# A change to a kernel

A Trainium2 kernel in raw Bass. Each change is traced through the code before it is run; then its result is given, and at the end why.

## The inputs

From the reference program:

~~~python
D_MODEL = 1024
BATCH = 1
SEQ = 1024
DEPTH = 2
CTX_LEN = 256
GRID_W = 64
N_MIXERS = 2
NA_HEADS = 16
NA_HEAD_DIM = D_MODEL // NA_HEADS
NA_WIN_ROWS = 8
NA_WIN_COLS = 16
DIFF_HEADS = 8
DIFF_HEAD_DIM = D_MODEL // (2 * DIFF_HEADS)
ROPE_THETA = 10000.0
Q_BLOCK = 128
N_EXPERTS = 16
N_GROUPS = 4
EXPERTS_PER_GROUP = N_EXPERTS // N_GROUPS
TOP_K = 2
D_EXPERT = 1024
N_MOD = 6
NORM_EPS = 1e-6
N_NA_LAYERS = (DEPTH + 1) // 2
N_DIFF_LAYERS = DEPTH // 2
kernel_name = "hybrid_natten_diffattn_grouped_moe_dit"
_drawn_inputs = setup_inputs
def setup_inputs(seed: int = 0) -> dict:
    key = jax.random.key(seed)
    ks = jax.random.split(key, 19)
    d = D_MODEL
    inv = d ** -0.5
    def normal(k, shape, std):
        return jax.random.normal(k, shape, jnp.float32) * std
    return {
        "x": normal(ks[0], (BATCH, SEQ, d), 1.0),
        "c": normal(ks[1], (BATCH, d), 1.0),
        "ctx": normal(ks[2], (BATCH, CTX_LEN, d), 1.0),
        "c_ctx": normal(ks[3], (d,), 1.0),
        "mod_w": normal(ks[4], (DEPTH, d, N_MOD * d), 0.5 * inv),
        "mod_b": normal(ks[5], (DEPTH, N_MOD * d), 0.02),
        "norm_mix": 1.0 + normal(ks[6], (DEPTH, d), 0.02),
        "norm_ffn": 1.0 + normal(ks[7], (DEPTH, d), 0.02),
        "w_qkv": normal(ks[8], (DEPTH, d, 3 * d), inv),
        "w_o": normal(ks[9], (DEPTH, d, d), inv),
        "na_rpb": normal(ks[10], (N_NA_LAYERS, NA_HEADS, 2 * NA_WIN_ROWS - 1, 2 * NA_WIN_COLS - 1), 0.1),
        "diff_lambda": normal(ks[11], (N_DIFF_LAYERS, 4, DIFF_HEAD_DIM), 0.1),
        "diff_subln": 1.0 + normal(ks[12], (N_DIFF_LAYERS, 2 * DIFF_HEAD_DIM), 0.02),
        "router_w": normal(ks[13], (d, N_EXPERTS), inv),
        "router_b": normal(ks[14], (N_EXPERTS,), 0.01),
        "expert_w_gate": normal(ks[15], (DEPTH, N_EXPERTS, d, D_EXPERT), inv),
        "expert_w_up": normal(ks[16], (DEPTH, N_EXPERTS, d, D_EXPERT), inv),
        "expert_w_down": normal(ks[17], (DEPTH, N_EXPERTS, D_EXPERT, d), D_EXPERT ** -0.5),
        "final_norm": 1.0 + normal(ks[18], (d,), 0.02),
    }
def setup_inputs(seed=0):
    import zlib
    import numpy as np
    out = dict(_drawn_inputs(seed))
    spreads = {}
    factors = {'norm_mix': 3.398, 'na_rpb': 4.908, 'diff_subln': 8.0, 'final_norm': 2.908}
    for name, (base, spread) in spreads.items():
        noise = np.random.default_rng([zlib.crc32(name.encode()), seed]).standard_normal(out[name].shape)
        drawn = base * np.exp(spread * noise) if base else spread * noise
        out[name] = jnp.asarray(drawn.astype(out[name].dtype))
    for name, factor in factors.items():
        out[name] = (out[name] * factor).astype(out[name].dtype)
    return out
~~~

## The kernel

This version passes the check below. Parts that the changes do not touch are left out, as marked.

~~~python
# ... lines 1 to 5 stand in the diff
F32 = mybir.dt.float32
I32 = mybir.dt.int32
ACT = mybir.ActivationFunctionType
ALU = mybir.AluOpType
AX = mybir.AxisListType
P = 128
D = 1024
KD = D // P
SEQ, CTX = 1024, 256
LT, CT = SEQ // P, CTX // P
NT = LT + CT
NTOK = SEQ + CTX
GRID_W = 64
HALF = 512
NMOD = 6
NE, NG, EPG = 16, 4, 4
# ... lines 22 to 29 left out
NEAR = 3 * P
DROWS = 2 * GRID_H - 1
TILES = (NT, LT)
ROOMS = ((144, 320, 296, 232, 200, 160, 152, 144, 144, 144, 136, 128, 128, 128, 128),
# ... lines 34 to 42 stand in the diff
RESTS = tuple(2 * TILES[l] * P // REST[l] + NE for l in range(2))
SLOTS = tuple(SLOT0[l][FIXED] + (RESTS[l] + 1) * P for l in range(2))
NBLOCKS = tuple(n // P for n in SLOTS)
ROOM_MAX = max(max(r) for r in ROOMS)
ROOM0 = max(r[0] for r in ITEMS)
LAM_INIT = 0.8 - 0.6 * math.exp(-0.3 * (2 - 1))
C_ID, C_TRI, C_ONE, C_PERM = 0, 128, 256, 384
# ... lines 50 to 61 left out
def shape_constants():
# ... lines 63 to 86 left out
    c[:, C_RANK:] = np.concatenate([(*o, FIXED) for o in RANKS])
# ... lines 88 to 91 left out
                          (t % GRID_W).astype(np.float32)[:, None] * freq], axis=-1)
    cos, sin = np.cos(ang).T, np.sin(ang).T
# ... lines 94 to 99 stand in the diff
    def then(self, ins):
        ins.then_inc(self.sem, 1)
        self.n += 1
        self.eng.wait_ge(self.sem, self.base + self.n)
# ... lines 104 to 111 left out
def build(nc, a):
    out = a["out"]
    dram = lambda name, shape, dt=F32: nc.dram_tensor(name, shape, dt, kind="Internal").ap()
    mods = dram("mods", [2, 2, NMOD * D])
    toep = dram("toep", [3, BLOCK_W, 16 * DROWS, BLOCK_W])
    h_dram = dram("h_rows", [NTOK, D])
    x_rows = dram("x_rows", [SEQ, D])
    slot_pairs = dram("slot_pairs", [SEQ, 2], I32)
# ... lines 120 to 134 left out
    with top:
# ... lines 136 to 141 left out
        table = sb(top, "table", [P, 64], I32)
# ... lines 143 to 145 left out
        ident = con[:, C_ID:C_ID + P]
# ... lines 147 to 152 left out
        UNIT = 4 * HALF
# ... lines 154 to 229 left out
        EARLY = (("q", 0, 512), ("k", 0, 512), ("q", 512, 512), ("k", 512, 512))
# ... lines 231 to 240 left out
        def mix_norm(l, source, hT, wq, w_in):
            T = NT
            with ExitStack() as c:
                junk = sb(c, "junk", [P, D])
                diag = sb(c, "rstd_diagonal", [P, 2, P])
                s_ss, s_rstd, s_sc, s_x, s_tr, s_eva, s_evd = (sem(c, n) for n in (
# ... lines 247 to 250 left out
                else:
                    YR = 5
# ... lines 253 to 259 left out
                at = lambda u, lag: 0 <= u - lag < T
# ... lines 261 to 347 left out
                def _(pool):
                    def gather(t):
                        if t >= YR:
                            pool.wait_ge(s_x, t - YR + 1)
                        for i in range(2):
                            nc.gpsimd.indirect_dma_start(out=y[:, t % YR, i, :], out_offset=None, in_=ys,
                                                         in_offset=bass.IndirectOffsetOnAxis(slots[:, t, i:i + 1], 0)).then_inc(s_in[t % YR], 16)
# ... lines 355 to 365 left out
        def ffn_norm(l, rw, oT, wo, wo_in, wq):
            T = TILES[l]
            PAIRS = T // 2
            HK = KD // 2
            streams = 2 if T > LT else 1
            with ExitStack() as c:
# ... lines 372 to 387 left out
                s_rows, s_y, s_g, s_x, s_ss, s_rstd, s_sc, s_h, s_tr, s_eva, s_evd, s_rt, s_lp, s_rw, s_ps = (sem(c, n) for n in (
# ... lines 389 to 391 left out
                s_st = [sem(c, f"h_stored{n}") for n in range(2)]
# ... lines 393 to 675 left out
        def neighbourhood(hT, oT, wo_in, wq, w_in):
            with ExitStack() as c:
# ... lines 678 to 688 left out
                T_INT, T_EDGE, T_ALL = 0, NEAR + CTX, 2 * (NEAR + CTX)
# ... lines 690 to 694 left out
                NPIECE, RING = 4 * len(UNITS), 3
# ... lines 696 to 719 left out
                NS = len(order)
                N_INT, N_LAT = 6, LT
# ... lines 722 to 1209 left out
        def differential(hT, oT, wo_in, wq, w_in):
            with ExitStack() as c:
# ... lines 1212 to 1250 left out
                NM, NQK, NROT, NC = len(chunks), 5, 4, 6
                NV = 4
                SIDE = 2 * P
                ahead = (*EARLY, ("k", 1024, 256), ("v", 0, 4), ("v", 8, 2), ("v", 4, 4))
# ... lines 1255 to 1260 left out
                rounds = ((0, 4), (4, 8), (8, NT))
# ... lines 1262 to 1318 left out
                def _(pe):
# ... lines 1320 to 1393 left out
                    def group(g, par, first=False, last=False):
                        for t in range(LT):
                            final = last and t == LT - 1
# ... lines 1397 to 1535 left out
                def _(dve):
# ... lines 1537 to 1571 left out
                    def maxima(g, t, which=(0, 1, 2)):
                        at = (g * LT + t) * NC
# ... lines 1574 to 1652 left out
        def load_piece(sp, l, ring, p_in, e, q):
            part = lambda n: a[n].rearrange("l e d f -> (l e d) f")[bass.ds((e + l * NE) * D, D), :].rearrange("(k p) f -> p k f", p=P)
            if q < 4:
                sp.dma_start(ring[:, q, :, 0:256], part("expert_w_gate")[:, :, q * 256:(q + 1) * 256]).then_inc(p_in[q], 16)
                sp.dma_start(ring[:, q, :, 256:512], part("expert_w_up")[:, :, q * 256:(q + 1) * 256]).then_inc(p_in[q], 16)
            else:
                sp.dma_start(ring[:, q], part("expert_w_down")[:, :, (q - 4) * HALF:(q - 3) * HALF]).then_inc(p_in[q], 16)
        def experts(l, ring, p_in, token, gate, xg, s_xg):
# ... lines 1661 to 1687 stand in the diff
                own = sb(c, "item_gate", [P, 2, 1])
                xT = sb(c, "item_xT", [P, KD, CM])
# ... lines 1690 to 1693 left out
                s_ix, s_own, s_part, s_xt, s_xT, s_gu, s_sg, s_a, s_y, s_yT, s_yt, s_yr, s_st, s_go = (sem(c, n) for n in (
# ... lines 1695 to 1700 left out
                if l == 1:
                    at_z = rows[:, 2, HALF:HALF + 4]
                    at_zi = slots[:, LT:NT, :].rearrange("p t i -> p (t i)")
                    flat = lambda q, r: ring[:, q, :, :].rearrange("p k f -> p (k f)")[:, r * D:(r + 1) * D]
                    pair = ((x[:, LT, :], x[:, LT + 1, :]), (yr[:, 1, :], yr[:, 2, :]), (xg[:, 1, :], xg[:, 2, :]),
                            (flat(0, 0), flat(0, 1)), (flat(0, 2), flat(0, 3)), (flat(1, 0), flat(1, 1)), (flat(1, 2), flat(1, 3)),
                            (flat(2, 0), flat(2, 1)))
                    freed = (0, 0, 0, 2, 2, 4, 4, 6)
                    zrow, zjunk = flat(2, 2), flat(2, 3)
                    zpair = (flat(3, 0), flat(3, 1))
# ... lines 1711 to 1719 stand in the diff
                W = T * NE
                NB_ALL = NBLOCKS[l]
                B0, C0 = len(blocks(0)), room(0)
                work = ring[:, 4:6, :, :].rearrange("p q k f -> p (q k f)")
# ... lines 1724 to 1734 left out
                key, rank, room_of, slot0, jump, order = (r(n, NE) for n in ("key", "rank", "room", "slot0", "jump", "order"))
# ... lines 1736 to 1758 left out
                xtb = lambda r, head=False: bank(r % 4 if head else (0, 1, 6, 7)[r % 4])
# ... lines 1760 to 1762 left out
                def _(dve):
# ... lines 1764 to 1827 left out
                    total = bank(7, 256, 256 + NE)
# ... lines 1829 to 1891 left out
                    def item_tables():
                        ch.then(v.tensor_scalar(nitem[:, :], src[:, NE - 1:NE], float(F), None, ALU.add))
                        i3 = cmpt[:, :].rearrange("p (i e) -> p i e", e=NE)
                        ch.then(v.tensor_tensor(i3, bc(con[:, C_IOTA:C_HALF].unsqueeze(2), [P, 64, NE]), bc(src[:, :].unsqueeze(1), [P, 64, NE]), ALU.is_ge))
                        ch.then(v.tensor_reduce(tab[:, :], i3, AX.X, ALU.add))
                        ch.then(v.tensor_copy(table[:, 0:F], order[:, 0:F]))
# ... lines 1898 to 1904 stand in the diff
                        dve.wait_ge(s_xg, 16 * B0)
                        v.tensor_copy(token[:, B0:], TOK[:, B0:]).then_inc(s_idx, 1)
# ... lines 1907 to 1914 left out
                    def take_x(j):
                        m = per_round(j)
                        for r in range(KD // m):
                            dve.wait_ge(s_xt, turned(j) + r + 5)
# ... lines 1919 to 1925 stand in the diff
                        for b, (r0, r1) in enumerate(blocks(j)):
                            r = r1 - r0
                            nc.vector.tensor_scalar(yr[0:r, b, :], rows[0:r, 0, :], gates(j, b, 0, r), None, ALU.mult).then_inc(s_part, 1)
                            dve.wait_ge(s_part, halves(j) + 2 * b + 1)
                            nc.vector.scalar_tensor_tensor(out=yr[0:r, b, :], in0=rows[0:r, 1, :], scalar=gates(j, b, 1, r), in1=yr[0:r, b, :],
                                                           op0=ALU.mult, op1=ALU.add).then_inc(s_part, 1)
                    def gated(j, h, b, r0, r1):
# ... lines 1933 to 1965 left out
                    def last_tokens():
                        ch = Steps(dve, s_zc)
                        v = nc.vector
                        own_token = token[:, LASTB:LASTB + 1]
                        ch.then(v.tensor_scalar(at_zi[:, 0:1], own_token, 3, None, ALU.logical_shift_right))
                        ch.then(v.tensor_scalar(at_zi[:, 1:2], own_token, 7, None, ALU.logical_shift_right))
                        ch.then(v.tensor_copy(at_z[:, 0:1], own_token))
                        ch.then(v.tensor_copy(at_z[:, 1:3], at_zi[:, 0:2]))
                        ch.then(v.scalar_tensor_tensor(out=at_z[:, 3:4], in0=at_z[:, 1:2], scalar=float(GRID_W - BLOCK_W), in1=at_z[:, 0:1],
                                                       op0=ALU.mult, op1=ALU.add))
# ... lines 1976 to 1991 stand in the diff
                            nc.vector.tensor_tensor(pair[t][0], pair[t][0], pair[t][1], ALU.add).then_inc(s_sum, 1)
                            dve.wait_ge(s_sum, t + 1)
                            nc.vector.tensor_tensor(x[:, t, :], x[:, t, :], pair[t][0], ALU.add).then_inc(s_x, 1)
                        def scaled(t):
                            if t == 0:
                                dve.wait_ge(s_nr, 16)
                            dve.wait_ge(s_x, t + 1)
                            dve.wait_ge(s_rs, 2 * t + 2)
# ... lines 2000 to 2007 stand in the diff
                        for b in range(6):
# ... lines 2009 to 2030 left out
                        for h in range(2):
                            cols = slice(h * HALF, (h + 1) * HALF)
                            dve.wait_ge(s_my, h + 1)
                            nc.vector.tensor_tensor(zrow[:, cols], zrow[:, cols], bank(6 + h), ALU.add).then_inc(s_zz, 1)
                        dve.wait_ge(s_zz, 2)
                        dve.wait_ge(s_zss, 1)
                        dve.wait_ge(s_rs, 2 * LT + 2)
                        nc.vector.scalar_tensor_tensor(out=zrow, in0=zrow, scalar=rstd[:, LT:LT + 1], in1=final_row,
                                                       op0=ALU.mult, op1=ALU.mult).then_inc(s_zo, 1)
                    def item(j):
# ... lines 2041 to 2047 stand in the diff
                            if isinstance(j, int) and j == 0:
                                if b == 0:
                                    marked(0)
                                    item_tables()
                                elif b == 1:
                                    marked(1)
                                elif b == 5:
                                    tables()
# ... lines 2056 to 2066 stand in the diff
                        if l == 0:
                            mixed_rows(j)
                        for h in range(2):
                            if by_rows(j):
                                dve.wait_ge(s_y, j * 8 + 4 * h + 12)
                            else:
                                dve.wait_ge(s_yt, yrows(j) + h + 1)
                            for b, (r0, r1) in enumerate(blocks(j)):
                                m = gated(j, h, b, r0, r1)
                            m.then_inc(s_yr, 1)
                    if l == 1:
# ... lines 2078 to 2090 stand in the diff
                    for v in range(2 - l):
                        sp.dma_start(rows[:, v, :], mods[l, v, 5 * D:6 * D].partition_broadcast(P)).then_inc(s_tok, 16)
                    for q in range(4):
                        if q == 2:
                            sp.wait_ge(s_xg, 16 * B0)
                        load_piece(sp, l, ring, p_in, 0, q)
# ... lines 2097 to 2106 left out
                    with sp.Fori(1, n) as i:
                        e = sp.value_load(table[0:1, bass.ds(i, 1)], min_val=0, max_val=NE - 1)
                        for q in range(6):
                            if q < 4:
                                sp.wait_ge(s_gu, i * 8 + 2 * q + 2)
                            else:
                                sp.wait_ge(s_y, i * 8 + 4 * (q - 4) + 4)
                            load_piece(sp, l, ring, p_in, e, q)
# ... lines 2115 to 2134 stand in the diff
                        pool.wait_ge(s_ix, j - F)
                        index = idx
                    pool.sem_inc(s_go, 1)
                    for n, (r0, r1) in enumerate(blocks(j)):
                        nc.gpsimd.indirect_dma_start(out=xg[0:r1 - r0, n, :], out_offset=None, in_=h_dram,
                                                     in_offset=bass.IndirectOffsetOnAxis(index[0:r1 - r0, n:n + 1], 0)).then_inc(s_xg, 16)
                    pool.wait_ge(s_xg, moved(j + 1))
                @block.gpsimd
                def _(pool):
                    pool.wait_ge(s_idx0, B0)
                    for b, (r0, r1) in enumerate(blocks(0)):
                        nc.gpsimd.indirect_dma_start(out=xg[0:r1 - r0, b, :], out_offset=None, in_=h_dram,
                                                     in_offset=bass.IndirectOffsetOnAxis(token[0:r1 - r0, b:b + 1], 0)).then_inc(s_xg, 16)
                    pool.sem_inc(s_xt, 4)
                    pool.wait_ge(s_idx, 1)
                    for j in range(1, F + 1):
                        gather(pool, j)
                        if l == 1 and j == 1:
                            pool.dma_start(final_row, a["final_norm"].partition_broadcast(P)).then_inc(s_nr, 16)
                            pool.wait_ge(s_zero, 1)
                            pool.dma_start(ys[SLOT0[l][F]:SLOT0[l][F] + P, :], yr[:, 2, :]).then_inc(s_zs, 16)
                        if l == 1 and j == 3:
# ... lines 2157 to 2179 stand in the diff
                                                             in_offset=bass.IndirectOffsetOnAxis(slots[:, t, i:i + 1], 0)).then_inc(s_pair[t], 16)
                        def root(t):
                            nc.gpsimd.tensor_scalar(std[:, t:t + 1], ss[:, t:t + 1], 1.0 / D, EPS, ALU.mult, ALU.add).then_inc(s_rs, 1)
# ... lines 2183 to 2196 stand in the diff
                                for i in range(2):
                                    nc.gpsimd.indirect_dma_start(out=zpair[i], out_offset=None, in_=ys,
                                                                 in_offset=bass.IndirectOffsetOnAxis(at_zi[:, i:i + 1], 0)).then_inc(s_back, 16)
                            pool.wait_ge(s_ss, t + 1)
# ... lines 2201 to 2209 left out
                def _(pe):
# ... lines 2211 to 2263 left out
                    def narrow_item(j):
# ... lines 2265 to 2279 left out
                        pe.wait_ge(s_a, j * 8 + 8)
                        for h in range(2):
                            pe.wait_ge(p_in[4 + h], j * 16 + 16)
                        for f in range(FB):
                            for h in range(2):
                                m = nc.tensor.matmul(bank(4)[side(h)], aT[:, f, 0:NARROW], ring[:, 4 + h, f, :],
# ... lines 2286 to 2323 stand in the diff
                            return narrow_item(j)
                        C = room(j)
                        pe.wait_ge(s_xT, turned(j + 1))
                        for b in range(FB):
                            if b % 2 == 0:
# ... lines 2329 to 2340 stand in the diff
                                    inverted()
                                elif b == 5 and l == 1:
                                    pe.wait_ge(s_ch, CH_GATE[0])
                                    for h in range(2):
                                        m = nc.tensor.matmul(TWICE[h * NARROW:(h + 1) * NARROW, :], ident[:, 0:NARROW], gate[:, 0, :], start=True, stop=True)
                                        if h:
                                            m.then_inc(s_twice, 1)
                        if isinstance(j, int) and j == 0:
# ... lines 2349 to 2359 stand in the diff
                            for b, (r0, r1) in enumerate(blocks(j)):
                                m = nc.tensor.transpose(bank(rowb[b], o, o + P)[0:r1 - r0], yT[:, d % 2, r0:r1], ident)
                            if d % 4 == 3:
                                m.then_inc(s_yt, 1)
# ... lines 2364 to 2370 stand in the diff
                                pe.wait_ge(p_in[4 + h], j * 16 + 16)
                                for f in range(FB):
# ... lines 2373 to 2380 stand in the diff
                            if d % 4 == 0:
                                pe.wait_ge(p_in[4 + d // 4], j * 16 + 16)
                            for f in range(FB):
                                m = nc.tensor.matmul(yb(j, d), ring[:, 4 + d // 4, f, (d % 4) * P:(d % 4 + 1) * P], aT[:, f, 0:C],
                                                     start=f == 0, stop=f == FB - 1)
                            m.then_inc(s_y, 1)
# ... lines 2387 to 2390 left out
                    for j in range(F):
                        item(j)
                    n = count(pe)
# ... lines 2394 to 2400 stand in the diff
                    if OLD:
                        act.sem_inc(s_st, OLD_ST)
                    def narrow_item(j):
                        for n in range(2):
                            act.wait_ge(s_gu, j * 8 + 4 * n + 12)
                            nc.scalar.activation(sg[:, n, 0:2 * P], bank(2 * n, 0, 2 * P), ACT.Silu).then_inc(s_sg, 4)
                        act.wait_ge(s_yr, j * 2 + 2)
# ... lines 2408 to 2410 left out
                    def item(j):
                        if narrow(j):
                            return narrow_item(j)
                        C = room(j)
                        for b in range(FB):
                            act.wait_ge(s_gu, j * 8 + b + 9)
                            nc.scalar.activation(sg[:, b % 2, 0:C], gub(j, b, 0), ACT.Silu).then_inc(s_sg, 1)
                        for d in range(0 if by_rows(j) else KD):
                            act.wait_ge(s_y, j * 8 + d + 9)
                            nc.scalar.activation(yT[:, d % 2, 0:C], yb(j, d), ACT.Copy).then_inc(s_yT, 1)
                        act.wait_ge(s_yr, j * 2 + 2)
                        for b, (r0, r1) in enumerate(blocks(j)):
                            act.dma_start(ys[bass.ds(slot(j) + r0, r1 - r0), :], yr[0:r1 - r0, b, :]).then_inc(s_st, 16)
                    m = per_round(0)
                    for q in range(KD // m):
                        act.wait_ge(s_xt, q + 5)
                        nc.scalar.activation(xT[:, q * m:(q + 1) * m, 0:room(0)],
                                             xtb(q, True)[:, 0:m * 256 if m > 1 else room(0)].rearrange("p (k c) -> p k c", k=m)[:, :, 0:room(0)], ACT.Copy).then_inc(s_xT, 1)
                    for j in range(F):
                        item(j)
                    act.wait_ge(s_ch, CH_TABLE[0])
# ... lines 2432 to 2440 stand in the diff
                            nc.scalar.activation(pair[t][1], x[:, t, :], ACT.Square, accum_out=ss[:, t:t + 1]).then_inc(s_ss, 1)
                        for b in range(6):
                            silu(b)
                        for t in range(LT):
                            if t + 6 < FB:
                                silu(t + 6)
# ... lines 2447 to 2453 stand in the diff
        s_xin = [sem(top, f"x_in{n}") for n in range(len(X_LOADS))]
        def load_x(sp, n):
# ... lines 2456 to 2461 left out
        for l in range(2):
# ... lines 2463 to 2472 left out
            with ExitStack() as c:
                ring = sb(c, "expert_ring", [P, 6, KD, HALF])
                p_in = [sem(c, f"piece_in{n}") for n in range(6)]
                token = sb(c, "slot_tokens", [P, NBLOCKS[l]], I32)
                gate = rows[:, 2, 0:2 * NBLOCKS[l]].rearrange("p (v n) -> p v n", v=2)
                xg = sb(c, "gathered", [P, -(-ROOM_MAX // P), D])
                s_xg = sem(c, "x_gathered")
# ... lines 2480 to 2506 left out
~~~

## The check

Each version is built for the chip and then run in the instruction-level simulator with its race detector on. The run must end, and the outputs must be finite and agree with the reference within bounds. A version can fail by a data race, a semaphore race, a deadlock, NaN or inf, wrong values, a read of memory that it has not written, or a refusal by the build. The simulator fills memory that was never written with NaN and refuses most reads of bytes that still belong to an earlier tile.

## Change 1, to the kernel above

~~~diff
--- before.py
+++ after.py
@@ -1,5 +1,6 @@
 import math
 from contextlib import ExitStack
+from dataclasses import dataclass
 import concourse.bass as bass
 import numpy as np
 from concourse import mybir
@@ -34,9 +35,10 @@
          (144, 272, 224, 208, 200, 168, 144, 128, 128, 128, 128, 128, 128, 64, 64))
 NARROW = 64
 FIXED = NE - 1
-FIRST = (FIXED, FIXED - 1)
+FIRST = (FIXED, 6)
 REST = (P, NARROW)
 RANKS = (tuple(range(FIXED)), (0, 1, 13, 2, 14, *range(3, 13)))
+BEHIND = FIXED - FIRST[1]
 ITEMS = tuple(tuple(r[n] for n in o) for r, o in zip(ROOMS, RANKS))
 BLOCKS0 = tuple([sum(-(-m // P) for m in r[:n]) for n in range(NE)] for r in ITEMS)
 SLOT0 = tuple([n * P for n in b] for b in BLOCKS0)
@@ -94,6 +96,14 @@
     trig = np.concatenate([np.tile(cos, (4, 1)), np.concatenate([-sin, sin, -sin, sin])], axis=1)
     tok = np.concatenate([np.arange(NT)[None, :] * P + p[:, None], np.tile(np.arange(P), (P, 1)), np.tile(1 + np.arange(ROOM0), (P, 1))], axis=1)
     return c, np.ascontiguousarray(trig, np.float32), np.ascontiguousarray(tok, np.float32)
+@dataclass(frozen=True)
+class Behind:
+    n: object
+    k: int
+    def __add__(self, m):
+        return Behind(self.n, self.k + m)
+    def __mul__(self, m):
+        return self.n * m + self.k * m
 class Steps:
     def __init__(self, eng, sem, base=0):
         self.eng, self.sem, self.base, self.n = eng, sem, base, 0
@@ -1661,27 +1671,40 @@
             FB = D // P
             CM = ROOM_MAX
             F = FIRST[l]
-            LASTB = BLOCKS0[l][F]
+            LASTB = BLOCKS0[l][FIXED - 1]
             NB = -(-CM // P)
-            room = lambda j: ITEMS[l][j] if isinstance(j, int) and j < F else REST[l]
-            slot = lambda j: SLOT0[l][j] if isinstance(j, int) and j < F else j * P + (SLOT0[l][FIXED] - F * P)
+            def fixed(j):
+                if isinstance(j, Behind):
+                    return F + j.k
+                return j if isinstance(j, int) and j < F else None
+            room = lambda j: REST[l] if fixed(j) is None else ITEMS[l][fixed(j)]
+            slot = lambda j: j * P + (SLOT0[l][FIXED] - F * P) if fixed(j) is None else SLOT0[l][fixed(j)]
             narrow = lambda j: room(j) == NARROW
-            first_block = lambda j: BLOCKS0[l][j] if isinstance(j, int) and j < F else j + (BLOCKS0[l][FIXED] - F)
-            blocks = lambda j: [(n * P, min(room(j), (n + 1) * P)) for n in range(-(-room(j) // P))]
-            per_round = lambda j: 2 if room(j) <= 256 else 1
+            final = lambda j: isinstance(j, Behind) and j.k == BEHIND - 2
+            x0 = lambda j: NARROW if isinstance(j, Behind) and j.k == 0 else 0
+            first_block = lambda j: j + (BLOCKS0[l][FIXED] - F) if fixed(j) is None else BLOCKS0[l][fixed(j)]
+            rows_of = lambda m: [(n * P, min(m, (n + 1) * P)) for n in range(-(-m // P))]
+            blocks = lambda j: rows_of(room(j))
+            rounds = lambda m: KD // 2 if m <= 256 else KD
+            per_round = lambda j: KD // rounds(room(j))
             by_rows = lambda j: room(j) <= P
             def before(amounts, rest):
-                total = [sum(amounts[:n]) for n in range(F + 1)]
-                return lambda j: total[j] if isinstance(j, int) and j <= F else j * rest + (total[F] - F * rest)
-            moved = before([16 * len(blocks(j)) for j in range(F)], 16)
-            stored = before([16 * (2 if narrow(j) else len(blocks(j))) for j in range(F)], 32 if REST[l] == NARROW else 16)
-            narrows = before([int(narrow(j)) for j in range(F)], int(REST[l] == NARROW))
+                total = [sum(amounts[:n]) for n in range(FIXED + 1)]
+                def at(j):
+                    if isinstance(j, Behind):
+                        return j.n * rest + (total[F + j.k] - F * rest)
+                    return total[j] if isinstance(j, int) and j <= F else j * rest + (total[F] - F * rest)
+                return at
+            ahead = lambda amounts, rest: [rest if n == F else m for n, m in enumerate(amounts)]
+            moved = before(ahead([16 * len(rows_of(m)) for m in ITEMS[l]], 16), 16)
+            stored = before([16 * (2 if m == NARROW else len(rows_of(m))) for m in ITEMS[l]], 32 if REST[l] == NARROW else 16)
+            narrows = before([int(m == NARROW) for m in ITEMS[l]], int(REST[l] == NARROW))
             OLD = F if REST[l] == NARROW else 0
             OLD_ST = 32 * OLD
-            halves = before([2 * len(blocks(j)) for j in range(F)], 2)
-            turned = before([KD // per_round(j) for j in range(F)], KD // 2)
-            turned_back = lambda j: sum(0 if by_rows(n) else KD for n in range(j))
-            yrows = lambda j: sum(0 if by_rows(n) else 2 for n in range(j))
+            halves = before([2 * len(rows_of(m)) for m in ITEMS[l]], 2)
+            turned = before(ahead([rounds(m) for m in ITEMS[l]], KD // 2), KD // 2)
+            turned_back = lambda j: sum(0 if m <= P else KD for m in ITEMS[l][:fixed(j)])
+            yrows = lambda j: sum(0 if m <= P else 2 for m in ITEMS[l][:fixed(j)])
             LAST_STEPS = 8
             with ExitStack() as c:
                 idx = sb(c, "item_tokens", [P, 1], I32)
@@ -1711,9 +1734,9 @@
                     same = aT[:, 0, P:2 * P]
                     final_row = rows[:, 1, :]
                     s_pair = [sem(c, f"y_in{n}") for n in range(LT)]
-                    (s_zero, s_zs, s_nr, s_xz, s_zx, s_zxT, s_zc, s_id, s_sum, s_x, s_ss, s_rs, s_h, s_xs, s_out, s_back, s_my, s_zz,
+                    (s_zero, s_zs, s_nr, s_xb, s_bx, s_bxT, s_zc, s_id, s_sum, s_x, s_ss, s_rs, s_h, s_xs, s_out, s_back, s_my, s_zz,
                      s_zss, s_zo, s_fin, s_pz, s_zy) = (sem(c, n) for n in (
-                        "last_zero", "last_cleared", "final_row_in", "last_x_gathered", "last_x_transposed", "last_xT_ready", "last_token_steps",
+                        "last_zero", "last_cleared", "final_row_in", "behind_x_gathered", "behind_x_transposed", "behind_xT_ready", "last_token_steps",
                         "last_tokens_along", "pair_sum", "x_added", "ss_done", "rstd_steps", "out_rows", "x_stored", "out_stored",
                         "last_x_back", "last_shared", "last_x_steps", "last_ss", "last_out", "last_out_stored", "last_slots_in", "last_rows_summed"))
                 T = TILES[l]
@@ -1898,7 +1921,7 @@
                         END = F + RESTS[l] + 1
                         ch.then(v.tensor_scalar(table[:, F:END], tab[:, 0:END - F], float(NE - 1), None, ALU.min))
                         if F < FIXED:
-                            ch.then(v.tensor_copy(table[:, 63:64], order[:, F:FIXED]))
+                            ch.then(v.tensor_copy(table[:, 64 - BEHIND:64], order[:, F:FIXED]))
                         CH_TABLE[0] = ch.n
                     def tables():
                         dve.wait_ge(s_inv, 1)
@@ -1919,7 +1942,7 @@
                             nc.vector.tensor_copy(xT[:, r * m:(r + 1) * m, 0:room(j)],
                                                   xtb(r)[:, 0:m * 256 if m > 1 else room(j)].rearrange("p (k c) -> p k c", k=m)[:, :, 0:room(j)]).then_inc(s_xT, 1)
                     def gates(j, b, n, r):
-                        if isinstance(j, int):
+                        if fixed(j) is not None:
                             return gate[0:r, n, first_block(j) + b:first_block(j) + b + 1]
                         return own[0:r, n, :]
                     def mixed_rows(j):
@@ -1976,16 +1999,17 @@
                         ch.then(v.scalar_tensor_tensor(out=at_z[:, 3:4], in0=at_z[:, 2:3], scalar=float(BLOCK_W - GRID_W * GRID_H), in1=at_z[:, 3:4],
                                                        op0=ALU.mult, op1=ALU.add))
                         ch.then(v.tensor_copy(at_zi[:, 2:3], at_z[:, 3:4]))
-                    def last_columns():
+                    def behind_columns():
                         for r in range(4):
-                            dve.wait_ge(s_zx, r + 1)
-                            nc.vector.tensor_copy(xT[:, 2 * r:2 * r + 2, P:2 * P],
-                                                  xtb(r)[:, 0:512].rearrange("p (k c) -> p k c", k=2)[:, :, 0:P]).then_inc(s_zxT, 1)
+                            dve.wait_ge(s_bx, r + 1)
+                            nc.vector.tensor_copy(xT[:, 2 * r:2 * r + 2, NARROW:NARROW + ITEMS[l][F]],
+                                                  xtb(r)[:, 0:512].rearrange("p (k c) -> p k c", k=2)[:, :, 0:ITEMS[l][F]]).then_inc(s_bxT, 1)
+                    def last_same():
                         dve.wait_ge(s_id, 1)
                         nc.vector.tensor_scalar(same, bank(2, 0, P), at_z[:, 0:1], None, ALU.is_equal).then_inc(s_zc, 1)
-                    def last_item():
+                    def last_item(z):
                         def product(b):
-                            dve.wait_ge(s_sg, n * 8 + b + 1)
+                            dve.wait_ge(s_sg, z * 8 + b + 1)
                             nc.vector.tensor_tensor(aT[:, b, 0:P], sg[:, b % 2, 0:P], bank((b % 2) * 2 + 1, 0, P), ALU.mult).then_inc(s_a, 1)
                         def combined(t):
                             dve.wait_ge(s_pair[t], 32)
@@ -2000,8 +2024,8 @@
                             nc.vector.scalar_tensor_tensor(out=pair[t][0], in0=x[:, t, :], scalar=rstd[:, t:t + 1], in1=final_row,
                                                            op0=ALU.mult, op1=ALU.mult).then_inc(s_h, 1)
                         def gated_rows(h):
-                            dve.wait_ge(s_st, OLD_ST + stored(n))
-                            dve.wait_ge(s_y, n * 8 + 4 * h + 12)
+                            dve.wait_ge(s_st, OLD_ST + stored(z))
+                            dve.wait_ge(s_y, z * 8 + 4 * h + 12)
                             cols = slice(h * HALF, (h + 1) * HALF)
                             nc.vector.scalar_tensor_tensor(out=yr[:, 0, cols], in0=bank(4 + h), scalar=gate[:, 0, LASTB:LASTB + 1],
                                                            in1=rows[:, 0, cols], op0=ALU.mult, op1=ALU.mult).then_inc(s_yr, 1)
@@ -2041,7 +2065,7 @@
                         if narrow(j):
                             return narrow_item(j)
                         C = room(j)
-                        if not isinstance(j, int):
+                        if fixed(j) is None:
                             dve.wait_ge(s_yr, j * 2)
                             nc.vector.tensor_copy(own[:, 0:2 - l, :], gate[:, 0:2 - l, bass.ds(first_block(j), 1)]).then_inc(s_own, 1)
                         for b in range(FB):
@@ -2056,11 +2080,13 @@
                             dve.wait_ge(s_sg, j * 8 + b + 1)
                             nc.vector.tensor_tensor(aT[:, b, 0:C], sg[:, b % 2, 0:C], gub(j, b, 1), ALU.mult).then_inc(s_a, 1)
                         take_x(j + 1)
-                        if l == 1 and j == F - 1:
-                            last_columns()
+                        if l == 1 and isinstance(j, int) and j == F - 1:
+                            behind_columns()
+                        if final(j):
+                            last_same()
                         if l == 1 and len(blocks(j)) > 2:
                             dve.wait_ge(s_zs, 16)
-                        if not isinstance(j, int):
+                        if fixed(j) is None:
                             dve.wait_ge(s_own, j - (F - 1))
                         if not isinstance(j, int) or j:
                             dve.wait_ge(s_st, OLD_ST + stored(j))
@@ -2078,13 +2104,15 @@
                         nc.vector.memset(yr[:, 2, :], 0.0).then_inc(s_zero, 1)
                     for j in range(F):
                         item(j)
-                        if l == 1 and j == F - 2:
-                            last_tokens()
                     n = count(dve)
                     with dve.Fori(F, n) as j:
                         item(j)
                     if l == 1:
-                        last_item()
+                        for k in range(BEHIND - 1):
+                            if k == BEHIND - 2:
+                                last_tokens()
+                            item(Behind(n, k))
+                        last_item(Behind(n, BEHIND - 1))
                 @block.sync
                 def _(sp):
                     sp.dma_start(tok[:, :], a["tokens"]).then_inc(s_tok, 16)
@@ -2115,20 +2143,22 @@
                     if l == 0:
                         sp.wait_ge(s_cols, 64)
                     if l == 1:
-                        e = sp.value_load(table[0:1, 63:64], min_val=0, max_val=NE - 1)
-                        for q in range(6):
-                            if q < 4:
-                                sp.wait_ge(s_gu, n * 8 + 2 * q + 2)
-                            else:
-                                sp.wait_ge(s_y, n * 8 + 4 * (q - 4) + 4)
-                            load_piece(sp, l, ring, p_in, e, q)
+                        for k in range(BEHIND):
+                            i = Behind(n, k)
+                            e = sp.value_load(table[0:1, 64 - BEHIND + k:65 - BEHIND + k], min_val=0, max_val=NE - 1)
+                            for q in range(6):
+                                if q < 4:
+                                    sp.wait_ge(s_gu, i * 8 + 2 * q + 2)
+                                else:
+                                    sp.wait_ge(s_y, i * 8 + 4 * (q - 4) + 4)
+                                load_piece(sp, l, ring, p_in, e, q)
                         for t in range(LT):
                             sp.wait_ge(s_h, t + 1)
                             sp.dma_start(grid_rows(out[0], t), pair[t][0]).then_inc(s_out, 16)
                         sp.wait_ge(s_out, 16 * LT)
                 def gather(pool, j):
                     pool.wait_ge(s_xt, turned(j) + 4)
-                    if isinstance(j, int):
+                    if fixed(j) is not None:
                         index = token[:, first_block(j):first_block(j) + len(blocks(j))]
                     else:
                         nc.gpsimd.tensor_copy(idx[:, :], token[:, bass.ds(first_block(j), 1)]).then_inc(s_ix, 1)
@@ -2157,23 +2187,28 @@
                             pool.dma_start(slot_pairs.rearrange("(t p) i -> p t i", p=P), slots[:, 0:LT, :]).then_inc(s_xs, 16)
                             for t in range(LT):
                                 pool.dma_start(x_rows[t * P:(t + 1) * P, :], x[:, t, :]).then_inc(s_xs, 16)
-                        if l == 1 and j == F - 2:
-                            nc.gpsimd.indirect_dma_start(out=xg[:, 1, :], out_offset=None, in_=h_dram,
-                                                         in_offset=bass.IndirectOffsetOnAxis(token[:, LASTB:LASTB + 1], 0)).then_inc(s_xz, 16)
                     if l == 1:
-                        pool.wait_ge(s_xs, 16 * (LT + 1))
-                        pool.wait_ge(s_zc, 4)
-                        nc.gpsimd.indirect_dma_start(out=at_zi[:, 0:2], out_offset=None, in_=slot_pairs,
-                                                     in_offset=bass.IndirectOffsetOnAxis(token[:, LASTB:LASTB + 1], 0)).then_inc(s_pz, 16)
-                        pool.wait_ge(s_pz, 16)
+                        for b, (r0, r1) in enumerate(rows_of(ITEMS[l][F])):
+                            at = BLOCKS0[l][F] + b
+                            nc.gpsimd.indirect_dma_start(out=xg[0:r1 - r0, 1 + b, :], out_offset=None, in_=h_dram,
+                                                         in_offset=bass.IndirectOffsetOnAxis(token[0:r1 - r0, at:at + 1], 0)).then_inc(s_xb, 16)
                     pool.wait_ge(s_ch, CH_TABLE[0])
                     n = count(pool)
                     with pool.Fori(F, n) as j:
                         gather(pool, j + 1)
                     if l == 1:
+                        z = Behind(n, BEHIND - 1)
+                        for k in range(1, BEHIND):
+                            gather(pool, Behind(n, k))
+                        pool.wait_ge(s_xs, 16 * (LT + 1))
+                        pool.wait_ge(s_zc, 4)
+                        pool.sem_inc(s_go, 1)
+                        nc.gpsimd.indirect_dma_start(out=at_zi[:, 0:2], out_offset=None, in_=slot_pairs,
+                                                     in_offset=bass.IndirectOffsetOnAxis(token[:, LASTB:LASTB + 1], 0)).then_inc(s_pz, 16)
+                        pool.wait_ge(s_pz, 16)
                         def pairs(t):
                             if freed[t]:
-                                pool.wait_ge(s_gu, n * 8 + 8 + freed[t])
+                                pool.wait_ge(s_gu, z * 8 + 8 + freed[t])
                                 pool.sem_inc(s_go, 1)
                             for i in range(2):
                                 nc.gpsimd.indirect_dma_start(out=pair[t][i], out_offset=None, in_=ys,
@@ -2183,14 +2218,13 @@
                             pool.wait_ge(s_rs, 2 * t + 1)
                             nc.gpsimd.tensor_tensor(rstd[:, t:t + 1], std[:, t:t + 1], con[:, C_HALF:C_HALF + 1], ALU.pow).then_inc(s_rs, 1)
                         pool.wait_ge(s_zs, 16)
-                        pool.wait_ge(s_zx, 4)
-                        pool.wait_ge(s_st, OLD_ST + stored(n))
+                        pool.wait_ge(s_st, OLD_ST + stored(z))
                         pool.sem_inc(s_go, 1)
                         for t in range(LT):
                             pairs(t)
                         for t in range(LT):
                             if t == 2:
-                                pool.wait_ge(s_gu, n * 8 + 16)
+                                pool.wait_ge(s_gu, z * 8 + 16)
                                 pool.sem_inc(s_go, 1)
                                 nc.gpsimd.indirect_dma_start(out=zrow, out_offset=None, in_=x_rows,
                                                              in_offset=bass.IndirectOffsetOnAxis(token[:, LASTB:LASTB + 1], 0)).then_inc(s_back, 16)
@@ -2286,38 +2320,41 @@
                                                      start=f == 0, stop=f == FB - 1)
                                 if f == FB - 1:
                                     m.then_inc(s_y, 4)
-                    def last_transposes():
-                        pe.wait_ge(s_xz, 16)
+                    def behind_transposes():
+                        pe.wait_ge(s_xb, 16 * len(rows_of(ITEMS[l][F])))
                         for r in range(4):
                             pe.wait_ge(s_xT, turned(F) + r + 1)
-                            for k in (2 * r, 2 * r + 1):
-                                m = nc.tensor.transpose(xtb(r)[:, (k % 2) * 256:(k % 2) * 256 + P], xg[:, 1, k * P:(k + 1) * P], ident)
-                            m.then_inc(s_zx, 1)
+                            for b, (r0, r1) in enumerate(rows_of(ITEMS[l][F])):
+                                for k in (2 * r, 2 * r + 1):
+                                    o = (k % 2) * 256
+                                    m = nc.tensor.transpose(xtb(r)[:, o + r0:o + r1], xg[0:r1 - r0, 1 + b, k * P:(k + 1) * P],
+                                                            ident[0:r1 - r0, 0:r1 - r0])
+                            m.then_inc(s_bx, 1)
                     def last_along():
                         pe.wait_ge(s_zc, 3)
                         nc.tensor.matmul(bank(2, 0, P), at_z[:, 0:1].to_broadcast([P, P]), ident, start=True, stop=True).then_inc(s_id, 1)
-                    def last_item():
-                        pe.wait_ge(s_xT, turned(n + 1))
+                    def last_item(z):
+                        pe.wait_ge(s_xT, turned(z + 1))
                         for b in range(FB):
                             if b % 2 == 0:
-                                pe.wait_ge(p_in[b // 2], n * 32 + 32)
+                                pe.wait_ge(p_in[b // 2], z * 32 + 32)
                             if b >= 2:
-                                pe.wait_ge(s_a, n * 8 + b - 1)
+                                pe.wait_ge(s_a, z * 8 + b - 1)
                             for w in range(2):
                                 for k in range(KD):
                                     m = nc.tensor.matmul(bank((b % 2) * 2 + w, 0, P), ring[:, b // 2, k, w * 256 + (b % 2) * P:w * 256 + (b % 2 + 1) * P],
-                                                         xT[:, k, P:2 * P], start=k == 0, stop=k == KD - 1)
+                                                         xT[:, k, 0:P], start=k == 0, stop=k == KD - 1)
                             m.then_inc(s_gu, 1)
-                        pe.wait_ge(s_yr, n * 2)
-                        pe.wait_ge(s_a, n * 8 + 8)
+                        pe.wait_ge(s_yr, z * 2)
+                        pe.wait_ge(s_a, z * 8 + 8)
                         for h in range(2):
-                            pe.wait_ge(p_in[4 + h], n * 16 + 16)
+                            pe.wait_ge(p_in[4 + h], z * 16 + 16)
                             for f in range(FB):
                                 m = nc.tensor.matmul(bank(4 + h), aT[:, f, 0:P], ring[:, 4 + h, f, :], start=f == 0, stop=f == FB - 1)
                             m.then_inc(s_y, 4)
                         pe.wait_ge(s_zc, LAST_STEPS)
                         for h in range(2):
-                            pe.wait_ge(s_yr, n * 2 + h + 1)
+                            pe.wait_ge(s_yr, z * 2 + h + 1)
                             nc.tensor.matmul(bank(6 + h), same, yr[:, 0, h * HALF:(h + 1) * HALF], start=True, stop=True).then_inc(s_my, 1)
                     def item(j):
                         if narrow(j):
@@ -2329,12 +2366,12 @@
                                 pe.wait_ge(p_in[b // 2], j * 32 + 32)
                             if b >= 2:
                                 pe.wait_ge(s_a, j * 8 + b - 1)
-                            if b == 1 and isinstance(j, int) and 0 < j < F and len(blocks(j - 1)) > 2:
+                            if b == 1 and fixed(j) and fixed(j) != F and len(rows_of(ITEMS[l][fixed(j) - 1])) > 2:
                                 pe.wait_ge(s_yr, j * 2)
                             for w in range(2):
                                 for k in range(KD):
                                     m = nc.tensor.matmul(gub(j, b, w), ring[:, b // 2, k, w * 256 + (b % 2) * P:w * 256 + (b % 2 + 1) * P],
-                                                         xT[:, k, 0:C], start=k == 0, stop=k == KD - 1)
+                                                         xT[:, k, x0(j):x0(j) + C], start=k == 0, stop=k == KD - 1)
                             m.then_inc(s_gu, 1)
                             if isinstance(j, int) and j == 0:
                                 if b == 3:
@@ -2349,11 +2386,13 @@
                             pe.wait_ge(s_ch, CH_END[0])
                         transposes(j + 1)
                         if l == 1 and isinstance(j, int) and j == F - 1:
-                            last_transposes()
+                            behind_transposes()
                         def back(d):
                             pe.wait_ge(s_yT, turned_back(j) + d + 1)
                             if d == 0:
                                 pe.wait_ge(s_xT, turned(j + 2))
+                                if l == 1 and isinstance(j, int) and j == F - 1:
+                                    pe.wait_ge(s_bxT, 4)
                             if d == 4:
                                 pe.wait_ge(s_yr, j * 2 + 1)
                             o = (d % 4) * P
@@ -2364,7 +2403,7 @@
                         pe.wait_ge(s_a, j * 8 + 8)
                         if not isinstance(j, int) or j:
                             pe.wait_ge(s_yr, j * 2)
-                        if l == 1 and isinstance(j, int) and j == F - 1:
+                        if final(j):
                             last_along()
                         if by_rows(j):
                             for h in range(2):
@@ -2373,8 +2412,7 @@
                                     m = nc.tensor.matmul(bank(4 + h)[0:C], aT[:, f, 0:C], ring[:, 4 + h, f, :],
                                                          start=f == 0, stop=f == FB - 1)
                                 m.then_inc(s_y, 4)
-                            if l == 1 and isinstance(j, int) and j == F - 1:
-                                pe.wait_ge(s_zxT, 4)
+                            if final(j):
                                 pe.wait_ge(s_zc, LAST_STEPS)
                             return
                         for d in range(KD):
@@ -2394,7 +2432,9 @@
                     with pe.Fori(F, n) as j:
                         item(j)
                     if l == 1:
-                        last_item()
+                        for k in range(BEHIND - 1):
+                            item(Behind(n, k))
+                        last_item(Behind(n, BEHIND - 1))
                 @block.scalar
                 def _(act):
                     nc.scalar.activation(sc[:, :], bank(7, 0, W), ACT.Sigmoid).then_inc(s_sig, 1)
@@ -2432,9 +2472,13 @@
                     n = count(act)
                     with act.Fori(F, n) as j:
                         item(j)
+                    end = n
                     if l == 1:
+                        end = Behind(n, BEHIND - 1)
+                        for k in range(BEHIND - 1):
+                            item(Behind(n, k))
                         def silu(b):
-                            act.wait_ge(s_gu, n * 8 + b + 9)
+                            act.wait_ge(s_gu, end * 8 + b + 9)
                             nc.scalar.activation(sg[:, b % 2, 0:P], bank((b % 2) * 2, 0, P), ACT.Silu).then_inc(s_sg, 1)
                         def square(t):
                             act.wait_ge(s_x, t + 1)
@@ -2447,7 +2491,7 @@
                             square(t)
                         act.wait_ge(s_zz, 2)
                         nc.scalar.activation(zjunk, zrow, ACT.Square, accum_out=ss[:, LT:LT + 1]).then_inc(s_zss, 1)
-                    act.wait_ge(s_st, OLD_ST + stored(n))
+                    act.wait_ge(s_st, OLD_ST + stored(end))
                     act.sem_inc(s_go, 1)
         x = sb(top, "x_res", [P, NT, D])
         X_LOADS = ((0, 2), (2, 5), (5, LT), (LT, NT))
~~~

### Trace

1. The diff, hunk by hunk.
- Constants: `FIRST = (FIXED, 6)`, and new `BEHIND` = 9.
- `Behind(n, k)`: a position k items after the runtime count `n`.
- Helpers: `LASTB`, `fixed`, `room`, `slot`, `first_block`, `before`, `ahead`, `turned`, `moved`, `stored`, `turned_back`, `yrows`.
- Semaphores `s_xz/s_zx/s_zxT` become `s_xb/s_bx/s_bxT`.
- Table: columns `64 - BEHIND:64` hold the experts of the items behind the loop.
- DVE: `behind_columns` (xT columns 64 and up), `last_same`, `last_item(z)`, and items `Behind(n, 0..7)` after the loop.
- SP: nine weight loads after the loop.
- Pool: the gather of item 6 into `xg` blocks 1 and 2, eight gathers behind the loop, and the `slot_pairs` gather moved after them.
- PE: `behind_transposes`, `x0(j)`, last item on xT 0:128.
- ACT: items behind the loop, and `end`.

2. Layer 1 sizes. `RANKS[1]` applied to `ROOMS[1]` gives items 0..14 = 144, 272, 64, 224, 64, 208, 200, 168, 144, 128 (six times). Blocks are 2,3,1,2,1,2,2,2,2,1,1,1,1,1,1, so `BLOCKS0` is 11 for item 6, 22 for item 14 and 23 at the end. `RESTS` = 2048//64 + 16 = 48 and NBLOCKS = 23 + 49 = 72. `gate` takes 144 columns of `rows[:, 2]`, below `at_z` at 512. This fits.

3. Does the table overlap? `END = F + RESTS[l] + 1` = 55, and the new copy fills 55:64 with `order[:, 6:15]`. They meet exactly. SP reads column 55+k for k = 0..8. Closed.

4. Do the counts survive the dummy item `n`? The last loop trip gathers and transposes rest item `n`: 16 on `s_xg`, 4 on `s_xt`. `ahead` puts those amounts at index F. `turned(Behind(n,1))` is therefore turned(n)+4, and `moved` adds 16. Item 6's own traffic goes to `s_xb`, `s_bx` and `s_bxT`. `Behind(n,0)` waits for `turned(j+1)`, including the dummy. For `z = Behind(n,8)`, z+1 indexes total[15]; the list has 16 entries. For `stored`, item 6 adds 32 for two blocks, as its two stores do; total[6] = 208 against 6·32 = 192, so the offset is positive. Closed.

5. Is `xg[1:3]` free for item 6? `gather(pool, F)` waits for `s_xt` at turned(6)+4, so item 5 (208 rows, blocks 0 and 1) is transposed, and item 1's block 2 before that. `gather(Behind(n,1))` overwrites `xg[1]`. With a loop trip its wait covers a transposition issued after `behind_transposes`, and the Trainium skill ("TensorE: Matmul & The Clock Gate") says matmuls complete in program order. With n == 6 the wait would cover only transposes before `behind_transposes`. The 16th expert has no fixed room, so rests are expected on this input. No finding, though n == 6 is not excluded by a printed line.

6. Do the item 6 columns survive? `behind_columns` writes xT 64:264; `CM` is 320. Rest items write 0:64, and `Behind(n,0)` reads `x0(j):x0(j)+C` = 64:264. `take_x(Behind(n,1))` then writes 0:168, over columns that item 6's gate/up matmuls read. It comes after the products of `s_sg`, whose SiLU waited on `s_gu` for all eight b, so those reads are finished. Item 5 itself reads 0:208 while `behind_columns` writes 64:264; that too follows item 5's products. Closed.

7. PSUM of `behind_transposes`: banks 0,1,6,7, each after `s_xT` at turned(F)+r+1, so the DVE has copied the previous contents. Item 5 is not by rows; its `back(0)` waits for `s_xT` turned(j+2) and now `s_bxT` 4. The DVE reaches `behind_columns` before it needs `s_yt`, and the pool issues the gather without a further wait. No cycle. The `gub`, `yb` and `rowb` definitions are left out.

8. The tail. `last_tokens` runs before `Behind(n,7)`: seven printed steps, and `last_same` makes 8 = `LAST_STEPS`. The pool waits for `s_zc` 4 only after gathering `Behind(n,8)`, which needs `Behind(n,7)` transposed, done by PE inside item `Behind(n,6)`. The DVE's steps do not depend on that pool wait. PE waits for `s_zc` 3 before `last_along` and 8 before leaving the final item, so bank 2 is read before `last_item` rewrites it. No deadlock.

9. Who supplies the rows of the last item in `ys`? ACT runs items 0..5, the loop, and `Behind(n, 0..7)`, that is items 6..13; `end = Behind(n, 8)` has no store. Item 14's result goes through `gated_rows`, `same` and banks 6 and 7 into `zrow`. Its slots in `ys` are still gathered: `pairs(t)` by `slots`, and `zpair` by `at_zi`. The design needs those rows to hold zero. The clearing line is `pool.dma_start(ys[SLOT0[l][F]:SLOT0[l][F] + P, :], yr[:, 2, :])`, which stands between two hunks and is unaltered.

10. With the old F = 14 that line cleared SLOT0[14], the last item. With F = 6 it clears rows 11·128 = 1408..1535, which belong to item 6 and are later overwritten by `Behind(n,0)`'s store. Rows 22·128 = 2816..2943, item 14's, receive no layer-1 write from the printed code. `LASTB` was moved to `BLOCKS0[l][FIXED - 1]`; this line was not.

11. What do rows 2816..2943 hold? `ys` appears without a layer index in `mix_norm` and in `experts`, which points to one DRAM tensor for both layers; its declaration is left out. On layer 0 the block counts are 2,3,3 and then eight of 2, so item 10 (room 136) begins at block 2+3+3+7·2 = 22. It stores rows 2816..2951. The stale rows are thus finite layer-0 expert output, written earlier, so neither NaN nor an unwritten read is expected.

12. Effect. For each token of item 14, `zpair` adds one unrelated layer-0 row where zero is required, and `zrow` then adds the true contribution from `bank(6 + h)` as well. The sum is normalised into the stored row. Up to 128 of 1024 output rows carry a whole spurious expert contribution.

13. Could the misplaced clear race first? Item 1 has three blocks, so the DVE waits for `s_zs` 16 before reusing `yr[:, 2]`; item 6's store follows that through the DVE and ACT. Ordered, no race.

14. Forecast: counts, table, columns and tail close. The zero-trip overlap of step 5 would need n == 6, which is not expected on this input. The stale last-item slots are met on every schedule and give finite wrong rows; were `ys` separate per layer, NaN would appear instead. Wrong values rank first.

Verdict before the run: it gives wrong values (chance of passing: 5 in 100).

### Result

The version failed with a data race.

~~~text
RaceCondition: Single-core race (core 0)
READ(item_tokens) without proper synchronization with prior op WRITE(item_tokens) which is Pool instruction #169, but this READ is only synchronized with Pool instructions through #140.
Prior Instruction I-7994 :  PL TensorCopy wait:S[x_transposed]>=72 out=[dt.int32@item_tokens_set:[[1, 128], [1, 1]]] in=[dt.int32@slot_tokens_set+28:[[65, 128], [1, 1]]]  update:S[item_tokens_set]++1
Current Instruction I-7999 :  PL DMACopy out=[dt.float32@gathered_set:[[3072, 128], [1, 1024]]] in=[dt.float32@h_rows_set:[[1024, 1280], [1, 1024]], dt.int32@item_tokens_set:[[1, 128], [1, 1]], R[Pool_last_index_7997]] queue=qPoolDynamic mode=Copy oob_is_err=True cce_op=AluOpType.bypass single_packet=False ant_dge_precooked=False  update:S[x_gathered]+=16
~~~

## Trying a fix

Pool's `TensorCopy` writes `item_tokens` and raises `item_tokens_set`; the gather reading it is synchronized only through Pool #140, not #169. Column 28 and wait 72 identify layer 0's `gather(pool, 15)`: `BLOCKS0[0][15]` is 28 and `turned(15) + 4` is 68 + 4. The changed test `fixed(j) is not None` sends integer `j == F` down the copying branch, where `wait_ge(s_ix, j - F)` waits for 0. The loop's gathers would also wait one short. The repair must send that gather back to `token`, as `isinstance(j, int)` did, and keep `Behind` there; the loop's counts then start at one again. Steps 9 to 12 found a second fault: the clear indexed by `F` must follow `LASTB` to item `FIXED - 1`.

~~~diff
--- before.py
+++ after.py
@@ -2159,5 +2159,5 @@
                 def gather(pool, j):
                     pool.wait_ge(s_xt, turned(j) + 4)
-                    if fixed(j) is not None:
+                    if isinstance(j, (int, Behind)):
                         index = token[:, first_block(j):first_block(j) + len(blocks(j))]
                     else:
@@ -2183,5 +2183,5 @@
                             pool.dma_start(final_row, a["final_norm"].partition_broadcast(P)).then_inc(s_nr, 16)
                             pool.wait_ge(s_zero, 1)
-                            pool.dma_start(ys[SLOT0[l][F]:SLOT0[l][F] + P, :], yr[:, 2, :]).then_inc(s_zs, 16)
+                            pool.dma_start(ys[SLOT0[l][FIXED - 1]:SLOT0[l][FIXED - 1] + P, :], yr[:, 2, :]).then_inc(s_zs, 16)
                         if l == 1 and j == 3:
                             pool.dma_start(slot_pairs.rearrange("(t p) i -> p t i", p=P), slots[:, 0:LT, :]).then_inc(s_xs, 16)
~~~

Integer `F` reads its one `token` column directly, so `item_tokens` is written only in the loop, where the k-th copy is followed by a wait for k. The clear again names rows 2816 to 2943, as before the change, and is still ordered by `s_zs`. No allocation or count of another semaphore moves. The remaining risk is a later fault that the early race hid, likely in left-out helpers that meet `Behind` or in the hand-over to the items behind the loop. Chance of passing: 73 in 100.

The patched version passed the check.

The run confirms that a copy-free `gather(pool, F)` ends the race; the patched version was not run on a chip. The test hunk cures it and gives up nothing of the change. The first try's "second fault" is not shown: no run tested the `ys` clear alone, and what it says rests on the left-out declaration of `ys` and lines that build `slots`. Lowering `F` by one in `pool.wait_ge(s_ix, j - F)` would be another place, with the extra copy kept (not run).

## Why change 1 failed

A Pool instruction that reads partitions which a different Q7 core wrote in an earlier Pool instruction needs a wait or an explicit drain ordered after that write. This gather's offsets lie in all 128 partitions of `item_tokens`, which the copy wrote, and a wait for 0 counts nothing. The message reports that missing order, and the Trainium skill's "GPSIMD Engine Reference" agrees: consecutive Pool instructions are no barrier between Q7 cores. Before the change, the plain integer test kept this gather off `idx`. Whether a chip would read stale or unset indices here is not shown (not run).

The trace in hindsight. No step visited the changed test in `gather`: step 1 leaves that line out, step 4 counts around the calls without following the branch, and step 5 follows only the `s_xt` wait. The "Closed" of step 4 and the "counts" that close in step 14 are therefore false for `s_ix`. It was assumed that the new test covers what `isinstance(j, int)` covered.

Steps 12 and 14, built on steps 9 to 11, forecast wrong values from the clear of `ys`. The arithmetic of the cleared rows stands, but step 12 asserted the effect while the declaration of `ys` and the lines that build `slots` are left out. The runs do not bear that forecast out: the first stopped at the race, which lies on layer 0, and the patched version moves the clear together with the test, so its pass does not show that the clear had to move.

To carry over. When a type test is replaced by a helper with a narrower range, call it with the boundary value each caller passes, here `j == F`. Check that the newly taken branch's semaphore wait counts every write made up to that call; here `j - F` is zero after the first copy.
